# Software-pipelining the mixer groups across three weight chunks, and splitting the hi/lo cut of the mixer outputs between the Vector and GpSimd engines

A Trainium2 kernel in raw Bass, reviewed for correctness before it was run.

## The reference

~~~python
import math
import jax
import jax.numpy as jnp
from jax import lax
import numpy as np
D_MODEL = 2048
BATCH = 1
SEQ = 256
DEPTH = 1
CHUNK = 64
SSM_EXPAND = 2
D_INNER = SSM_EXPAND * D_MODEL
SSM_HEAD_DIM = 64
SSM_HEADS = D_INNER // SSM_HEAD_DIM
SSM_GROUPS = 8
SSM_STATE = 128
CONV_K = 4
CONV_DIM = D_INNER + 2 * SSM_GROUPS * SSM_STATE
ATT_HEAD_DIM = 64
ATT_HEADS = D_MODEL // ATT_HEAD_DIM
ATT_KV_HEADS = 8
WINDOW = 128
WINDOW_CHUNKS = WINDOW // CHUNK
REL_BUCKETS = 32
REL_MAX_DIST = 128
D_FF = 4 * D_MODEL
EPS = 1e-6
Z_OFF = 0
XBC_OFF = Z_OFF + D_INNER
DT_OFF = XBC_OFF + CONV_DIM
Q_OFF = DT_OFF + SSM_HEADS
K_OFF = Q_OFF + ATT_HEADS * ATT_HEAD_DIM
V_OFF = K_OFF + ATT_KV_HEADS * ATT_HEAD_DIM
GA_OFF = V_OFF + ATT_KV_HEADS * ATT_HEAD_DIM
GB_OFF = GA_OFF + D_MODEL
IN_COLS = GB_OFF + D_MODEL
kernel_name = 'hybrid_ssd_swa_sink_encoder'
def _rmsnorm(x, w):
    x32 = x.astype(jnp.float32)
    y = x32 * lax.rsqrt(jnp.mean(x32 * x32, axis=-1, keepdims=True) + EPS)
    return (y * w.astype(jnp.float32)).astype(x.dtype)
def _gated_group_rmsnorm(y, z, w):
    b, t, _ = y.shape
    g = (y * jax.nn.silu(z)).astype(jnp.float32).reshape(b, t, SSM_GROUPS, -1)
    g = g * lax.rsqrt(jnp.mean(g * g, axis=-1, keepdims=True) + EPS)
    return (g.reshape(b, t, -1) * w.astype(jnp.float32)).astype(y.dtype)
def _causal_depthwise_conv(u, w, bias):
    out = lax.conv_general_dilated(
        u, w[:, None, :].astype(u.dtype), window_strides=(1,),
        padding=[(CONV_K - 1, 0)], dimension_numbers=('NWC', 'WIO', 'NWC'),
        feature_group_count=u.shape[-1])
    return out + bias.astype(u.dtype)
def _t5_bucket(rel):
    nb = REL_BUCKETS // 2
    ret = (rel > 0).astype(np.int32) * nb
    n = np.abs(rel)
    max_exact = nb // 2
    large = max_exact + (np.log(np.maximum(n, 1) / max_exact)
                         / np.log(REL_MAX_DIST / max_exact) * (nb - max_exact)).astype(np.int32)
    large = np.minimum(large, nb - 1)
    return (ret + np.where(n < max_exact, n, large)).astype(np.int32)
def _shift_chunks(t, n):
    if n == 0:
        return t
    nc = t.shape[1]
    pad = [(0, 0)] * t.ndim
    pad[1] = (n, 0)
    return jnp.pad(t, pad)[:, :nc]
def _ssd(xh, dt, A, Bm, Cm, d_skip):
    b, T, H, P = xh.shape
    L = CHUNK
    nc = T // L
    G = SSM_GROUPS
    E = H // G
    N = Bm.shape[-1]
    x_ = xh.reshape(b, nc, L, G, E, P)
    dt_ = dt.reshape(b, nc, L, G, E)
    Bc = Bm.reshape(b, nc, L, G, N)
    Cc = Cm.reshape(b, nc, L, G, N)
    a = dt_ * A.reshape(G, E)
    a_cs = jnp.cumsum(jnp.moveaxis(a, 2, -1), axis=-1)
    xdt = x_ * dt_[..., None]
    causal = np.tril(np.ones((L, L), dtype=bool))
    seg = a_cs[..., :, None] - a_cs[..., None, :]
    decay = jnp.exp(jnp.where(causal, seg, -jnp.inf))
    cb = jnp.einsum('bclgn,bcsgn->bcgls', Cc, Bc)
    y_diag = jnp.einsum('bcgls,bcgels,bcsgep->bclgep', cb, decay, xdt)
    def step(state, inp):
        B_c, C_c, xdt_c, acs_c = inp
        y_off = jnp.einsum('blgn,bgepn,bgel->blgep', C_c, state, jnp.exp(acs_c))
        w_end = jnp.exp(acs_c[..., -1:] - acs_c)
        state = (state * jnp.exp(acs_c[..., -1])[..., None, None]
                 + jnp.einsum('blgn,bgel,blgep->bgepn', B_c, w_end, xdt_c))
        return state, y_off
    init = jnp.zeros((b, G, E, P, N), jnp.float32)
    mv = lambda t: jnp.moveaxis(t, 1, 0)
    _, y_off = lax.scan(step, init, (mv(Bc), mv(Cc), mv(xdt), mv(a_cs)))
    y = y_diag + jnp.moveaxis(y_off, 0, 1) + x_ * d_skip.reshape(G, E)[:, :, None]
    return y.reshape(b, T, H * P)
def _swa_sinks(q, k, v, sinks, rel_bias):
    b, T, _ = q.shape
    L = CHUNK
    nc = T // L
    W = WINDOW_CHUNKS
    KV = ATT_KV_HEADS
    G = ATT_HEADS // KV
    d = ATT_HEAD_DIM
    qc = q.reshape(b, nc, L, KV, G, d)
    kc = k.reshape(b, nc, L, KV, d)
    vc = v.reshape(b, nc, L, KV, d)
    k_band = jnp.concatenate([_shift_chunks(kc, W - 1 - i) for i in range(W)], axis=2)
    v_band = jnp.concatenate([_shift_chunks(vc, W - 1 - i) for i in range(W)], axis=2)
    s = jnp.einsum('bcqkgd,bcskd->bckgqs', qc, k_band).astype(jnp.float32) * (d ** -0.5)
    s = s + rel_bias
    key_chunk = np.arange(nc)[:, None] - (W - 1) + np.arange(W * L)[None, :] // L
    valid = key_chunk >= 0
    s = jnp.where(valid[None, :, None, None, None, :], s, -jnp.inf)
    sink = sinks.astype(jnp.float32).reshape(KV, G)[None, None, :, :, None]
    m = jnp.maximum(s.max(axis=-1), sink)
    p = jnp.exp(s - m[..., None])
    denom = p.sum(axis=-1) + jnp.exp(sink - m)
    probs = (p / denom[..., None]).astype(v.dtype)
    o = jnp.einsum('bckgqs,bcskd->bcqkgd', probs, v_band)
    return o.reshape(b, T, KV * G * d)
def setup_inputs(seed: int = 0) -> dict:
    key = jax.random.key(seed)
    ks = jax.random.split(key, 20)
    f32 = jnp.float32
    def nrm(k, shape, fan_in):
        return jax.random.normal(k, shape, f32) * (fan_in ** -0.5)
    x = jax.random.normal(ks[0], (BATCH, SEQ, D_MODEL), f32)
    rel_table = jax.random.normal(ks[1], (REL_BUCKETS, ATT_HEADS), f32) * 0.5
    norm1_w = 1.0 + 0.05 * jax.random.normal(ks[2], (DEPTH, D_MODEL), f32)
    w_in = nrm(ks[3], (DEPTH, D_MODEL, IN_COLS), D_MODEL)
    conv_w = nrm(ks[4], (DEPTH, CONV_K, CONV_DIM), CONV_K)
    conv_b = 0.02 * jax.random.normal(ks[5], (DEPTH, CONV_DIM), f32)
    dt0 = jnp.exp(jax.random.uniform(ks[6], (DEPTH, SSM_HEADS), f32,
                                     math.log(1e-3), math.log(1e-1)))
    dt_bias = dt0 + jnp.log(-jnp.expm1(-dt0))
    a_log = jnp.log(jax.random.uniform(ks[7], (DEPTH, SSM_HEADS), f32, 1.0, 16.0))
    d_skip = 1.0 + 0.05 * jax.random.normal(ks[8], (DEPTH, SSM_HEADS), f32)
    ssm_norm_w = 1.0 + 0.05 * jax.random.normal(ks[9], (DEPTH, D_INNER), f32)
    sinks = 0.5 * jax.random.normal(ks[10], (DEPTH, ATT_HEADS), f32)
    w_proj_ssm = nrm(ks[11], (DEPTH, D_INNER, D_MODEL), D_INNER)
    w_proj_attn = nrm(ks[12], (DEPTH, ATT_HEADS * ATT_HEAD_DIM, D_MODEL), ATT_HEADS * ATT_HEAD_DIM)
    w_out = nrm(ks[13], (DEPTH, D_MODEL, D_MODEL), D_MODEL)
    norm2_w = 1.0 + 0.05 * jax.random.normal(ks[14], (DEPTH, D_MODEL), f32)
    w_up = nrm(ks[15], (DEPTH, D_MODEL, D_FF), D_MODEL)
    w_down = nrm(ks[16], (DEPTH, D_FF, D_MODEL), D_FF)
    final_norm_w = 1.0 + 0.05 * jax.random.normal(ks[17], (D_MODEL,), f32)
    return {'x': x, 'rel_table': rel_table, 'norm1_w': norm1_w, 'w_in': w_in,
            'conv_w': conv_w, 'conv_b': conv_b, 'dt_bias': dt_bias, 'a_log': a_log,
            'd_skip': d_skip, 'ssm_norm_w': ssm_norm_w, 'sinks': sinks,
            'w_proj_ssm': w_proj_ssm, 'w_proj_attn': w_proj_attn, 'w_out': w_out,
            'norm2_w': norm2_w, 'w_up': w_up, 'w_down': w_down,
            'final_norm_w': final_norm_w}
def reference(x, rel_table, norm1_w, w_in, conv_w, conv_b, dt_bias, a_log, d_skip,
              ssm_norm_w, sinks, w_proj_ssm, w_proj_attn, w_out, norm2_w, w_up,
              w_down, final_norm_w):
    b, T, _ = x.shape
    G, N = SSM_GROUPS, SSM_STATE
    qi = np.arange(CHUNK)[:, None]
    sj = np.arange(WINDOW_CHUNKS * CHUNK)[None, :]
    rel = sj - (WINDOW_CHUNKS - 1) * CHUNK - qi
    buckets = _t5_bucket(rel)
    rel_bias = rel_table[buckets].astype(jnp.float32)
    rel_bias = jnp.transpose(rel_bias, (2, 0, 1)).reshape(
        ATT_KV_HEADS, ATT_HEADS // ATT_KV_HEADS, CHUNK, WINDOW_CHUNKS * CHUNK)
    h = x
    for layer in range(DEPTH):
        u = _rmsnorm(h, norm1_w[layer])
        proj = u @ w_in[layer]
        z = proj[..., Z_OFF:XBC_OFF]
        xbc = proj[..., XBC_OFF:DT_OFF]
        dt_raw = proj[..., DT_OFF:Q_OFF]
        q = proj[..., Q_OFF:K_OFF]
        k = proj[..., K_OFF:V_OFF]
        v = proj[..., V_OFF:GA_OFF]
        gate_a = proj[..., GA_OFF:GB_OFF]
        gate_b = proj[..., GB_OFF:IN_COLS]
        xbc = jax.nn.silu(_causal_depthwise_conv(xbc, conv_w[layer], conv_b[layer]))
        xs = xbc[..., :D_INNER].reshape(b, T, SSM_HEADS, SSM_HEAD_DIM)
        Bm = xbc[..., D_INNER:D_INNER + G * N].reshape(b, T, G, N)
        Cm = xbc[..., D_INNER + G * N:].reshape(b, T, G, N)
        dt = jax.nn.softplus(dt_raw.astype(jnp.float32) + dt_bias[layer].astype(jnp.float32))
        A = -jnp.exp(a_log[layer].astype(jnp.float32))
        y_ssm = _ssd(xs, dt, A, Bm, Cm, d_skip[layer]).astype(h.dtype)
        y_ssm = _gated_group_rmsnorm(y_ssm, z, ssm_norm_w[layer])
        y_att = _swa_sinks(q, k, v, sinks[layer], rel_bias).astype(h.dtype)
        merged = (jax.nn.sigmoid(gate_a) * (y_ssm @ w_proj_ssm[layer])
                  + jax.nn.sigmoid(gate_b) * (y_att @ w_proj_attn[layer]))
        h = h + merged @ w_out[layer]
        u = _rmsnorm(h, norm2_w[layer])
        h = h + jnp.square(jax.nn.relu(u @ w_up[layer])) @ w_down[layer]
    return _rmsnorm(h, final_norm_w)
_drawn_inputs = setup_inputs
def setup_inputs(seed=0):
    import zlib
    import numpy as np
    out = dict(_drawn_inputs(seed))
    spreads = {}
    factors = {'conv_b': 4.045, 'd_skip': 9.565, 'sinks': 8.0}
    for name, (base, spread) in spreads.items():
        noise = np.random.default_rng([zlib.crc32(name.encode()), seed]).standard_normal(out[name].shape)
        drawn = base * np.exp(spread * noise) if base else spread * noise
        out[name] = jnp.asarray(drawn.astype(out[name].dtype))
    for name, factor in factors.items():
        out[name] = (out[name] * factor).astype(out[name].dtype)
    return out
~~~

## The kernel before

This version passed the check below.

Parts that the change does not touch are left out, as marked.

~~~python
from contextlib import ExitStack
import numpy as np
import concourse.bass as bass
from concourse import mybir
F32 = mybir.dt.float32
F32R = mybir.dt.float32r
ALU = mybir.AluOpType
ACT = mybir.ActivationFunctionType
AX = mybir.AxisListType
P = 128
T = 256
TB = T // P
D = 2048
DI = 4096
L = 64
NCH = T // L
SSM_H, SSM_G, NST = 64, 8, 128
HPG = SSM_H // SSM_G
ATT_H, KV, HD = 32, 8, 64
WIN = 2 * L
BUCKETS, MAX_DIST = 32, 128
DFF = 8192
EPS = 1e-6
Z_OFF = 0
XBC_OFF = DI
CONV_DIM = DI + 2 * SSM_G * NST
DT_OFF = XBC_OFF + CONV_DIM
Q_OFF = DT_OFF + SSM_H
K_OFF = Q_OFF + ATT_H * HD
V_OFF = K_OFF + KV * HD
GA_OFF = V_OFF + KV * HD
GB_OFF = GA_OFF + D
IN_COLS = GB_OFF + D
CW = 512
KT = D // P
KPU = 2
UPC = KT // KPU
RING = 4
UE = KPU * CW
MASKED = -1.0e30
CONV_T = CONV_DIM // P
C_CONVW = 0
C_CONVB = C_CONVW + 4 * CONV_T
C_N1 = C_CONVB + CONV_T
C_N2 = C_N1 + KT
C_SSMN = C_N2 + KT
C_SKIP = C_SSMN + DI // P
C_SINK = C_SKIP + DI // P
C_DTB = C_SINK + ATT_H
C_ALOG = C_DTB + 1
C_ALL = C_ALOG + 1
K_ID = 0
K_MASK = K_ID + P
SW = 3 * P
K_ONES = K_MASK + SW
K_ALL = K_ONES + P
LINE = 192
class Lin:
# ... lines 59 to 72 left out
    def val(self):
# ... lines 74 to 76 left out
        return v
def at(base, step, i):
    return Lin(base + step * i) if isinstance(i, int) else Lin(base).along(step, i)
def cut_at_off(i, size, off):
    return slice(off + i * size, off + (i + 1) * size) if isinstance(i, int) else bass.ds(i * size + off, size)
def cut_at(i, size):
    return slice(i * size, (i + 1) * size) if isinstance(i, int) else bass.ds(i * size, size)
class Chunk:
    def __init__(self, unit, units, number):
        self.unit = unit
        self.units = units
# ... lines 88 to 91 left out
DT_UNITS = 2
U_K = DT_UNITS
U_V, U_BC = U_K + UPC, U_K + 2 * UPC
U_Q = U_BC + 4 * UPC
U_X = U_Q + 4 * UPC
U_MERGE = U_X + 18 * UPC
MERGE_U = 5 * UPC
U_OUT = U_MERGE + 4 * MERGE_U - 2 * UPC
U_MLP = U_OUT + 4 * UPC
HALF_U = 8 * UPC + 4 * 2 * UPC
N_BC, N_Q, N_X, N_MERGE, N_OUT, N_MLP, HALF_N = 2, 6, 10, 28, 42, 46, 12
K_CHUNK, V_CHUNK = Chunk(Lin(U_K), UPC, Lin(0)), Chunk(Lin(U_V), UPC, Lin(1))
def q_chunk(j):
    return Chunk(at(U_Q, UPC, j), UPC, at(N_Q, 1, j))
def bc_chunk(j):
    return Chunk(at(U_BC, UPC, j), UPC, at(N_BC, 1, j))
def x_chunk(g):
    return Chunk(at(U_X, 2 * UPC, g), UPC, at(N_X, 2, g))
def z_chunk(g):
    return Chunk(at(U_X + UPC, 2 * UPC, g), UPC, at(N_X + 1, 2, g))
def ga_chunk(j):
    return Chunk(at(U_MERGE - 2 * UPC, MERGE_U, j), UPC, at(N_MERGE - 2, 4, j))
def gb_chunk(j):
    return Chunk(at(U_MERGE - UPC, MERGE_U, j), UPC, at(N_MERGE - 1, 4, j))
def ssm_chunk(j):
    return Chunk(at(U_MERGE, MERGE_U, j), 2 * UPC, at(N_MERGE, 4, j))
def att_chunk(j):
    return Chunk(at(U_MERGE + 2 * UPC, MERGE_U, j), UPC, at(N_MERGE + 1, 4, j))
def next_x(g):
    return Chunk(at(U_X + 2 * UPC, 2 * UPC, g), UPC, at(N_X + 2, 2, g))
def next_ga(j):
    return Chunk(at(U_MERGE + 3 * UPC, MERGE_U, j), UPC, at(N_MERGE + 2, 4, j))
def next_gb(j):
    return Chunk(at(U_MERGE + 4 * UPC, MERGE_U, j), UPC, at(N_MERGE + 3, 4, j))
def out_chunk(j):
    return Chunk(Lin(U_OUT + j * UPC), UPC, Lin(N_OUT + j))
def up_chunk(half, j, pair=None):
    unit = Lin(U_MLP + j * UPC).along(HALF_U, half)
    number = Lin(N_MLP + j).along(HALF_N, half)
    if pair is not None:
# ... lines 132 to 135 left out
def build(nc, x, w_in, w_ssm, w_att, w_out, w_up, w_down, rel_table, fnorm, cols_in, consts_in, onehot_in, out):
    decay_rows = nc.dram_tensor("decay_rows", (2, SSM_H, SW), F32).ap()
    bias_skew = nc.dram_tensor("bias_skew", (ATT_H, L, LINE), F32).ap()
    ctx = ExitStack()
    with ctx:
        def sb(name, shape, dt=F32, stack=ctx):
            return stack.enter_context(nc.sbuf_tensor(name, shape, dt))
        def sem(name):
            return ctx.enter_context(nc.semaphore(name))
# ... lines 145 to 203 left out
        acc = [ctx.enter_context(nc.psum_tensor(f"acc{n}", [P, 2, 512], F32)) for n in range(2)]
        mp = ctx.enter_context(nc.psum_tensor("mp", [P, 4, 512], F32))
# ... lines 206 to 220 left out
        dec_loaded, clamped, dec_exp, mix_ready = sem("dec_loaded"), sem("clamped"), sem("dec_exp"), sem("mix_ready")
        bias_loaded = sem("bias_loaded")
        scores_done, sm_step, shifted, exped = sem("scores_done"), sem("sm_step"), sem("shifted"), sem("exped")
        probs_ready, pT_done, pT_copied = sem("probs_ready"), sem("pT_done"), sem("pT_copied")
        pv_done, att_copied = sem("pv_done"), sem("att_copied")
        xT_done, xdt_ready, y_done, z_ready = sem("xT_done"), sem("xdt_ready"), sem("y_done"), sem("z_ready")
        gate_step, gated, squared, sumsq_done = sem("gate_step"), sem("gated"), sem("squared"), sem("sumsq_done")
        cb_step, fold_step, folded = sem("cb_step"), sem("fold_step"), sem("folded")
        gn_step, ms_ready, root_g_ready, y_out = sem("gn_step"), sem("ms_ready"), sem("root_g_ready"), sem("y_out")
        y_hi_done, y_lo_done = sem("y_hi_done"), sem("y_lo_done")
        qkv_ready, mg_step, mg_done = sem("qkv_ready"), sem("mg_step"), sem("mg_done")
        h_loaded, h_step, fw_loaded = sem("h_loaded"), sem("h_step"), sem("fw_loaded")
        relu_done, relu_sq, hT_hi_done, hT_lo_done = sem("relu_done"), sem("relu_sq"), sem("hT_hi_done"), sem("hT_lo_done")
        out_ready, stored = sem("out_ready"), sem("stored")
        def spread(ap, *dims):
            return bass.AP(ap.tensor, ap.offset, [list(ap.ap[0])] + [list(d) for d in dims])
        block = ctx.enter_context(nc.Block())
        @block.sync
        def _(sp):
# ... lines 240 to 242 left out
            sp.dma_start(consts[:, :], consts_in).then_inc(small_loaded, 16)
            def unit(n, src):
                slot = n.mod(RING)
                if n.c >= RING:
                    sp.wait_ge(lo_ready, (n + (1 - RING)).val())
                sp.dma_start(raw[:, slot, :].rearrange("p (k c) -> p k c", k=src.shape[1]), src).then_inc(loaded[slot], 16)
            def chunk(ch, w, col, row0=0):
                for u in range(ch.units):
                    r = row0 + u * KPU * P
# ... lines 252 to 254 left out
            for u in range(DT_UNITS):
                unit(Lin(u), w_in[u * (D // 2):(u + 1) * (D // 2), DT_OFF:DT_OFF + P].rearrange("(k p) c -> p k c", p=P))
            chunk(K_CHUNK, w_in, K_OFF)
            chunk(V_CHUNK, w_in, V_OFF)
            for j in range(4):
                chunk(bc_chunk(j), w_in, XBC_OFF + DI + j * CW)
            for j in range(4):
                chunk(q_chunk(j), w_in, Q_OFF + j * CW)
            chunk(x_chunk(0), w_in, XBC_OFF)
            with sp.Fori(0, SSM_G - 1) as g:
                chunk(z_chunk(g), w_in, g * CW + Z_OFF)
                chunk(next_x(g), w_in, g * CW + (XBC_OFF + CW))
            chunk(z_chunk(SSM_G - 1), w_in, Z_OFF + (SSM_G - 1) * CW)
            chunk(ga_chunk(0), w_in, GA_OFF)
            chunk(gb_chunk(0), w_in, GB_OFF)
            with sp.Fori(0, 3) as j:
                chunk(ssm_chunk(j), w_ssm, j * CW)
                chunk(att_chunk(j), w_att, j * CW)
                chunk(next_ga(j), w_in, j * CW + (GA_OFF + CW))
                chunk(next_gb(j), w_in, j * CW + (GB_OFF + CW))
            chunk(ssm_chunk(3), w_ssm, 3 * CW)
            chunk(att_chunk(3), w_att, 3 * CW)
# ... lines 277 to 288 left out
        @block.gpsimd
        def _(pool):
            pool.memset(kdup[:, :, 0:L], 0.0).then_inc(pads_ready, 1)
            pool.memset(v_win[0:L, 0, :], 0.0).then_inc(pads_ready, 1)
            pool.memset(xraw[:, :, 0:3], 0.0).then_inc(pads_ready, 1)
            def group_qkv(g):
                pool.tensor_copy(q_g[:, :, :], qatt[:, cut_at(g, 2), :]).then_inc(qkv_ready, 1)
                pool.tensor_copy(k_g[:, :], kdup[:, cut_at(g, 1), :].rearrange("p a t -> p (a t)")).then_inc(qkv_ready, 1)
                pool.tensor_copy(v_g[:, :, :], v_win[:, :, cut_at(g, HD)]).then_inc(qkv_ready, 1)
            def group(g):
                it = at(0, 1, g)
                pool.wait_ge(dec_exp, (it.times(2) + 2).val())
                pool.tensor_copy(cb_g[:, :], cbm[:, cut_at(g, 1), :].rearrange("p a t -> p (a t)")).then_inc(cb_step, 1)
                pool.wait_ge(cb_step, (it + 1).val())
                for k in range(2):
                    pool.tensor_tensor(dec[k][:, :, :], dec[k][:, :, :], spread(cb_g[:, :], (0, 4), (1, SW)), ALU.mult).then_inc(mix_ready, 1)
                pool.wait_ge(squared, (it + 1).val())
                pool.tensor_tensor(sq[:, 0:2, :], sq[:, 0:2, :], sq[:, 2:4, :], ALU.add).then_inc(fold_step, 1)
                pool.wait_ge(fold_step, (it + 1).val())
                pool.tensor_tensor(sq[:, 0, :], sq[:, 0, :], sq[:, 1, :], ALU.add).then_inc(folded, 1)
            pool.wait_ge(chunk_free[1], q_chunk(3).left.val())
            pool.wait_ge(cbm_ready, SSM_G)
            pool.wait_ge(kv_spread, 64)
            group_qkv(0)
            with pool.Fori(0, SSM_G - 1) as g:
                group(g)
                pool.wait_ge(pv_done, g + 1)
                group_qkv(g + 1)
            group(SSM_G - 1)
        @block.scalar
        def _(act):
            def cut(n, count, hooks=None):
                for u in range(count):
                    for hook in (hooks or {}).get(u, ()):
                        hook()
                    m = n + u
                    slot = m.mod(RING)
                    act.wait_ge(loaded[slot], (m.over(RING) + 1).times(16).val())
                    if m.c >= RING:
                        act.wait_ge(unit_used, (m + (1 - RING)).val())
                    act.activation(w_hi[:, slot, :], raw[:, slot, :], ACT.Copy).then_inc(hi_ready, 1)
            def wait_full(ch):
                act.wait_ge(unit_used, ch.end.val())
            def cut_chunk(ch, hooks=None):
                cut(ch.unit, ch.units, hooks)
            def statistics(r, src):
# ... lines 335 to 411 left out
            def queries_out(j):
                ch = q_chunk(j)
                wait_full(ch)
                act.activation(qatt[:, 4 * j:4 * j + 4, :], banks(ch), ACT.Copy, scale=HD ** -0.5).then_inc(chunk_free[ch.bank], 1)
            def conv_in(ch):
                wait_full(ch)
                act.activation(xraw[:, :, 3:3 + T], banks(ch), ACT.Copy).then_inc(chunk_free[ch.bank], 1)
# ... lines 419 to 427 left out
            cut_chunk(q_chunk(0), {3: [lambda: conv_in(bc_chunk(3))], 6: [lambda: conv_silu(Lin(3), bc[:, 12:16, :])]})
            for j in range(1, 4):
                cut_chunk(q_chunk(j), {3: [lambda: queries_out(j - 1)]})
            def first_loads():
                act.wait_ge(rows_stored, 32)
                load_decays(0)
                act.wait_ge(skew_stored, 16)
                load_bias(0)
            cut_chunk(x_chunk(0), {3: [lambda: queries_out(3)], 4: [first_loads]})
            def mixers(g, last):
                it = at(0, 1, g)
                z = z_chunk(g)
                def decay_clamp(k):
                    act.wait_ge(dec_loaded, at(64, 64, g).val())
                    for h in range(4):
                        for blk in range(TB):
                            s = tmcols[:, 2 + blk, cut_at(g * HPG + (4 * k + h), 1)]
                            lo, hi = (0, T) if blk == 0 else (T, SW)
                            ins = act.activation(dec[k][:, h, lo:hi], dec[k][:, h, lo:hi], ACT.Relu, bias=s, scale=-1.0)
                    ins.then_inc(clamped, 1)
                def decay_exp(k):
                    act.wait_ge(clamped, (it.times(2) + (k + 1)).val())
                    act.activation(dec[k][:, :, :], dec[k][:, :, :], ACT.Exp, scale=-1.0).then_inc(dec_exp, 1)
                def softmax_exp():
                    act.wait_ge(shifted, (it.times(2) + 2).val())
                    act.activation(smx[:, 1, :], smx[:, 1, :], ACT.Exp).then_inc(exped, 1)
                    act.activation(probs[:, :, :], probs[:, :, :], ACT.Exp).then_inc(exped, 1)
                def probsT_out():
                    act.wait_ge(pT_done, (it + 1).val())
                    act.activation(probsT[:, :, :], mp[:, 0:2, :], ACT.Copy).then_inc(pT_copied, 1)
                def z_silu():
                    wait_full(z)
                    act.activation(zs[:, :, :], banks(z), ACT.Silu).then_inc(chunk_free[1], 1)
                def square():
                    act.wait_ge(gated, (it + 1).val())
                    act.activation(sq, y32[:, cut_at(g, 4), :], ACT.Square).then_inc(squared, 1)
                def att_out():
                    act.wait_ge(pv_done, (it + 1).val())
                    act.activation(qatt[:, cut_at(g, 2), :], mp[:, 0, :].rearrange("p (j t) -> p j t", j=2),
                                   ACT.Copy).then_inc(att_copied, 1)
                def group_rstd():
                    act.wait_ge(ms_ready, (it + 1).val())
                    act.activation(rstd_g, ms_g, ACT.Sqrt).then_inc(root_g_ready, 1)
                def next_bias():
                    act.wait_ge(shifted, (it.times(2) + 2).val())
                    load_bias(g + 1)
                def next_decays():
                    act.wait_ge(y_done, (it + 1).val())
                    load_decays(g + 1)
                hooks = {0: [lambda: decay_clamp(0)], 1: [lambda: decay_clamp(1)],
                         2: [lambda: decay_exp(0), lambda: decay_exp(1)], 3: [lambda: conv_in(x_chunk(g))],
                         6: [lambda: conv_silu(it + 4, x_fm[:, :, :])], 8: [softmax_exp],
                         11: [probsT_out], 12: [z_silu], 13: [square], 14: [att_out], 15: [group_rstd]}
                if not last:
                    hooks[9] = [next_bias]
                    hooks[13] = [next_decays, square]
                cut(z.unit, 2 * UPC, hooks)
            with act.Fori(0, SSM_G - 1) as g:
                mixers(g, False)
            mixers(SSM_G - 1, True)
            def gate(ch, dst):
                wait_full(ch)
                act.activation(dst, acc[ch.bank][:, :, :], ACT.Sigmoid).then_inc(chunk_free[ch.bank], 1)
            def cut_y(part):
                if part == 0:
                    act.wait_ge(y_out, 4 * SSM_G)
                if part < 8:
                    dst, src = y_hi[:, cut_at(part, 4), :], y32[:, cut_at(part, 4), :]
                else:
                    dst, src = att_hi[:, cut_at(part - 8, 4), :], qatt[:, cut_at(part - 8, 4), :]
                act.activation(dst, src, ACT.Copy).then_inc(y_hi_done, 1)
            cut_chunk(gb_chunk(0), {3: [lambda: gate(ga_chunk(0), sga[:, :, :])] + [lambda p=p: cut_y(p) for p in range(0, 4)],
                                    5: [lambda p=p: cut_y(p) for p in range(4, 8)],
                                    7: [lambda p=p: cut_y(p) for p in range(8, 12)]})
            def merge_gates(j, last):
                cut_chunk(ssm_chunk(j), {3: [lambda: gate(gb_chunk(j), sgb[:, :, :])]})
                cut_chunk(att_chunk(j))
                if not last:
                    cut_chunk(next_ga(j))
                    def gate_a():
                        act.wait_ge(chunk_free[0], ssm_chunk(j).left.val())
                        gate(next_ga(j), sga[:, :, :])
                    def sgb_used():
                        act.wait_ge(mg_done, at(2, 2, j).val())
                    cut_chunk(next_gb(j), {3: [gate_a], 7: [sgb_used]})
            with act.Fori(0, 3) as j:
# ... lines 514 to 558 left out
        def _(dve):
            def cut(n, count, hooks=None):
                for u in range(count):
                    for hook in (hooks or {}).get(u, ()):
# ... lines 563 to 565 left out
                    dve.wait_ge(hi_ready, (m + 1).val())
                    dve.tensor_tensor(w_lo[:, slot, :], raw[:, slot, :], w_hi[:, slot, :], ALU.subtract).then_inc(lo_ready, 1)
            def wait_full(ch):
                dve.wait_ge(unit_used, ch.end.val())
            def cut_chunk(ch, hooks=None):
                cut(ch.unit, ch.units, hooks)
            def statistics(r, src, dst):
# ... lines 573 to 587 left out
            def stationary(r, wcol):
                for kp in range(KT // 2):
                    for j in range(2):
# ... lines 591 to 594 left out
                        dve.scalar_tensor_tensor(st_lo[:, k, :], src, scale, st_hi[:, k, :],
                                                 ALU.mult, ALU.subtract).then_inc(st_lo_done, 1)
            statistics(0, x_tm, x_tm)
            dve.wait_ge(small_loaded, 32)
# ... lines 599 to 622 left out
            def cumulate():
# ... lines 624 to 643 left out
                lower, upper = rows[:, 0:SW].rearrange("h (c l) -> h c l", l=L), rows[:, SW:2 * SW].rearrange("h (c l) -> h c l", l=L)
                def put(dst, c, add, last=False):
                    if c is None:
                        ins = dve.memset(dst, 0.0)
                    elif add is None:
                        ins = dve.tensor_copy(dst, acs[:, c, :])
                    else:
                        ins = dve.tensor_scalar(dst, acs[:, c, :], add, None, ALU.add)
                    ins.then_inc(dt_ready if last else dt_step, 1)
                for k, (c, add) in enumerate([(0, None), (1, tot[0]), (2, s01), (3, s012), (2, None), (3, tot[2])]):
                    put(lower[:, k, :], c, add)
# ... lines 655 to 662 left out
            def conv(k, tile0, ch):
                def half(t0):
                    def run():
                        if t0 == 0:
                            dve.wait_ge(chunk_free[ch.bank], ch.left.val())
                        base = k.times(15) + (4 * t0)
                        for tap in range(4):
                            for t in (t0, t0 + 1):
# ... lines 671 to 676 left out
                                else:
                                    dve.wait_ge(conv_step, (base + (2 * (tap - 1) + (t - t0) + 1)).val())
                                    ins = dve.scalar_tensor_tensor(xc[:, t, :], src, wcol, xc[:, t, :], ALU.mult, ALU.add)
                                ins.then_inc(conv_done if (tap, t) == (3, 3) else conv_step, 1)
                    return run
                return [half(0)], [half(2)]
# ... lines 683 to 685 left out
            a, b = conv(Lin(3), DI // P + 12, bc_chunk(3))
            cut_chunk(q_chunk(0), {4: a, 5: b})
            def mask_cb(g):
                dve.wait_ge(cb_done, g + 1)
                dve.tensor_tensor(cbm[:, g, :], mp[:, g % 4, 0:SW], mask, ALU.mult).then_inc(cbm_ready, 1)
            cut_chunk(q_chunk(1), {5: [lambda: mask_cb(0), lambda: mask_cb(1)], 6: [lambda: mask_cb(2), lambda: mask_cb(3)]})
            cut_chunk(q_chunk(2), {3: [lambda: mask_cb(4), lambda: mask_cb(5)], 4: [lambda: mask_cb(6), lambda: mask_cb(7)]})
            cut_chunk(q_chunk(3))
            cut_chunk(x_chunk(0))
            def mixers(g):
                it = at(0, 1, g)
                z = z_chunk(g)
                sm = it.times(7)
                pr = probs[:, :, :].rearrange("p b (h k) -> p (b h) k", k=WIN)
                mx, less, den, rec = (smx[:, n, :] for n in range(4))
                sk = spread(cols[:, cut_at_off(g, 4, C_SINK)], (1, 2), (0, TB), (2, 2))
                mx2 = mx.rearrange("p (e b t) -> p e b t", e=2, b=TB)
                def softmax_max():
                    dve.wait_ge(scores_done, (it + 1).val())
                    dve.wait_ge(bias_loaded, at(32, 32, g).val())
                    for e in range(2):
                        be = spread(bias_g[:, e, :], (0, TB), (2 * WIN, 2), (1, WIN))
# ... lines 708 to 711 left out
                    dve.memset(probs[0:L, :, 0:2 * WIN].rearrange("p e (t k) -> p e t k", t=2)[:, :, :, 0:L], MASKED).then_inc(sm_step, 1)
                    dve.wait_ge(sm_step, (sm + 2).val())
                    dve.tensor_reduce(mx, pr, AX.X, ALU.max).then_inc(sm_step, 1)
                    dve.wait_ge(sm_step, (sm + 3).val())
                    dve.tensor_tensor(mx2, mx2, sk, ALU.max).then_inc(sm_step, 1)
                def softmax_shift():
                    dve.wait_ge(sm_step, (sm + 4).val())
                    dve.tensor_tensor(less.rearrange("p (e b t) -> p e b t", e=2, b=TB), sk, mx2, ALU.subtract).then_inc(shifted, 1)
                    dve.tensor_tensor(pr, pr, spread(mx, (1, 8), (0, WIN)), ALU.subtract).then_inc(shifted, 1)
                def softmax_norm():
                    dve.wait_ge(exped, (it.times(2) + 2).val())
                    dve.tensor_reduce(den, pr, AX.X, ALU.add).then_inc(sm_step, 1)
                    dve.wait_ge(sm_step, (sm + 5).val())
                    dve.tensor_tensor(den, den, less, ALU.add).then_inc(sm_step, 1)
                    dve.wait_ge(sm_step, (sm + 6).val())
                    dve.reciprocal(rec, den).then_inc(sm_step, 1)
                    dve.wait_ge(sm_step, (sm + 7).val())
                    dve.tensor_tensor(pr, pr, spread(rec, (1, 8), (0, WIN)), ALU.mult).then_inc(probs_ready, 1)
                def times_dt():
                    dve.wait_ge(xT_done, (it + 1).val())
                    for blk in range(TB):
                        dts = spread(tmcols[:, blk, cut_at(g, HPG)], (1, HPG), (0, HD))
                        dve.tensor_tensor(xdt[:, blk, :].rearrange("p (h d) -> p h d", d=HD),
                                          mp[:, 2 + blk, :].rearrange("p (h d) -> p h d", d=HD), dts, ALU.mult).then_inc(xdt_ready, 1)
                yg = y32[:, cut_at(g, 4), :]
                def add_skip():
                    dve.wait_ge(y_done, (it + 1).val())
                    dve.wait_ge(silu_done, (it + 5).val())
                    for t in range(4):
                        src = mp[:, 2 + t // 2, (t % 2) * T:(t % 2 + 1) * T]
                        dve.scalar_tensor_tensor(yg[:, t, :], x_fm[:, t, :], cols[:, cut_at(g * 4 + (C_SKIP + t), 1)], src,
                                                 ALU.mult, ALU.add).then_inc(gate_step, 1)
                def gate():
                    dve.wait_ge(chunk_free[1], z.left.val())
                    dve.wait_ge(gate_step, at(4, 4, g).val())
                    dve.tensor_tensor(yg, yg, zs[:, :, :], ALU.mult).then_inc(gated, 1)
                def mean_square():
                    dve.wait_ge(sumsq_done, (it + 1).val())
                    dve.tensor_scalar(ms_g, mp[:, 1, 0:T], 1.0 / (4 * P), EPS, ALU.mult, ALU.add).then_inc(ms_ready, 1)
                def normalise():
                    gn = it.times(5)
                    y0, ms, t_ = rstd_g, ms_g, sq[:, 0, :]
# ... lines 754 to 759 left out
                    dve.wait_ge(gn_step, (gn + 3).val())
                    dve.tensor_scalar(t_, t_, -0.5, 1.5, ALU.mult, ALU.add).then_inc(gn_step, 1)
                    dve.wait_ge(gn_step, (gn + 4).val())
                    dve.tensor_tensor(t_, y0, t_, ALU.mult).then_inc(gn_step, 1)
                    dve.wait_ge(gn_step, (gn + 5).val())
                    for t in range(4):
                        dve.scalar_tensor_tensor(yg[:, t, :], yg[:, t, :], cols[:, cut_at(g * 4 + (C_SSMN + t), 1)], t_,
                                                 ALU.mult, ALU.mult).then_inc(y_out, 1)
                a, b = conv(it + 4, g * 4, x_chunk(g))
                cut(z.unit, 2 * UPC, {4: a, 5: b, 6: [softmax_max], 7: [softmax_shift],
                                      8: [times_dt], 9: [softmax_norm], 12: [add_skip], 13: [gate], 15: [mean_square]})
                normalise()
            with dve.Fori(0, SSM_G - 1) as g:
                mixers(g)
            mixers(SSM_G - 1)
            def cut_y(part):
                dve.wait_ge(y_hi_done, part + 1)
                lo, full, hi, s = (y_lo, y32, y_hi, cut_at(part, 4)) if part < 8 else (att_lo, qatt, att_hi, cut_at(part - 8, 4))
                dve.tensor_tensor(lo[:, s, :], full[:, s, :], hi[:, s, :], ALU.subtract).then_inc(y_lo_done, 1)
            cut_chunk(gb_chunk(0), {4: [lambda p=p: cut_y(p) for p in range(0, 4)],
                                    6: [lambda p=p: cut_y(p) for p in range(4, 8)]})
            for p in range(8, 12):
                cut_y(p)
            def merge(j, last):
                ssm, att = ssm_chunk(j), att_chunk(j)
                def mcols(b):
                    return merged[:, b, cut_at(j, CW)]
                def ssm_part():
                    wait_full(ssm)
                    dve.wait_ge(chunk_free[0], ssm.turn.val())
                    for b in range(TB):
                        dve.tensor_tensor(mcols(b), acc[0][:, b, :], sga[:, b, :], ALU.mult).then_inc(mg_step if b == 0 else chunk_free[0], 1)
                def att_part():
                    wait_full(att)
                    dve.wait_ge(chunk_free[1], att.turn.val())
                    for b in range(TB):
                        dve.tensor_tensor(sgb[:, b, :], acc[1][:, b, :], sgb[:, b, :], ALU.mult).then_inc(mg_step if b == 0 else chunk_free[1], 1)
                    dve.wait_ge(chunk_free[0], ssm.left.val())
                    dve.wait_ge(chunk_free[1], att.left.val())
# ... lines 799 to 813 left out
            def add_to_h(ch, j):
                wait_full(ch)
                for b in range(TB):
                    hs = h_tm[:, b, j * CW:(j + 1) * CW]
                    dve.tensor_tensor(hs, hs, acc[ch.bank][:, b, :], ALU.add).then_inc(h_step if b == 0 else chunk_free[ch.bank], 1)
            cut(out_chunk(0).unit + RING, UPC - RING)
            dve.wait_ge(h_loaded, 32)
# ... lines 821 to 825 left out
            def cut_h(half, j, pair=None):
                q = Lin(j).along(8, half)
                tiles = cut_at(j, 4)
                if pair is not None:
                    q = q.along(2, pair)
                    tiles = bass.ds(pair * 8 + 4 * j, 4)
                def run():
                    dve.wait_ge(hT_hi_done, (q + 1).val())
                    dve.tensor_tensor(hT_lo[:, tiles, :], relu2[:, :, :], hT_hi[:, tiles, :], ALU.subtract).then_inc(hT_lo_done, 1)
                return {6: [run]}
            with dve.Fori(0, 2) as half:
# ... lines 837 to 851 left out
        def _(pe):
            def start_chunk(ch):
                if ch.turn.c > 0:
                    pe.wait_ge(chunk_free[ch.bank], ch.turn.val())
            def token_major(ch, hi, lo, hooks=None):
                nk = ch.units * KPU
                start_chunk(ch)
                for u in range(ch.units):
# ... lines 860 to 873 left out
                    mm.then_inc(unit_used, 1)
            def feature_major(ch, hooks=None):
                start_chunk(ch)
                for u in range(ch.units):
# ... lines 878 to 914 left out
            pe.wait_ge(table_loaded, 32)
            pe.matmul(mp[0:ATT_H, 3, 0:LINE], relt_sb, onehot_sb, start=True, stop=True).then_inc(line_done, 1)
            feature_major(K_CHUNK)
            def dt_transposes():
# ... lines 919 to 929 left out
            def cb_products(groups):
                def run():
                    pe.wait_ge(silu_done, 4)
                    pe.wait_ge(tmcols_ready, 1)
                    pe.wait_ge(line_copied, 1)
                    for g in groups:
                        if g >= 4:
                            pe.wait_ge(cbm_ready, g - 3)
                        b_, c_ = bc[:, g, :], bc[:, SSM_G + g, :]
                        pe.matmul(mp[:, g % 4, 0:T], b_[:, 0:P], c_, start=True, stop=True)
                        pe.matmul(mp[:, g % 4, T:SW], b_[:, P:T], c_[:, P:T], start=True, stop=True).then_inc(cb_done, 1)
                return [run]
            feature_major(q_chunk(1), {1: cb_products(range(4)), 6: cb_products(range(4, 8))})
            feature_major(q_chunk(2))
            feature_major(q_chunk(3))
            feature_major(x_chunk(0))
            pe.wait_ge(cbm_ready, SSM_G)
            def mixers(g, last):
                it = at(0, 1, g)
                def scores_ready():
                    pe.wait_ge(qkv_ready, at(3, 3, g).val())
                def scores():
                    for b in range(TB):
                        for h in range(4):
                            ps = slice((h % 2) * HD, (h % 2 + 1) * HD)
                            for e in range(2):
                                c = 2 * b + e
# ... lines 957 to 959 left out
                    mm.then_inc(scores_done, 1)
                def x_transposes():
                    pe.wait_ge(silu_done, (it + 5).val())
                    for blk in range(TB):
                        for t in range(4):
                            mm = pe.transpose(mp[:, 2 + blk, t * P:(t + 1) * P], x_fm[:, t, blk * P:(blk + 1) * P], ident)
                    mm.then_inc(xT_done, 1)
                def p_transposes():
                    pe.wait_ge(probs_ready, (it + 1).val())
                    for b in range(TB):
# ... lines 970 to 972 left out
                    mm.then_inc(pT_done, 1)
                def ssd():
                    pe.wait_ge(xdt_ready, at(2, 2, g).val())
                    pe.wait_ge(mix_ready, at(2, 2, g).val())
                    for h in range(HPG):
                        t, hp = h // 2, slice((h % 2) * HD, (h % 2 + 1) * HD)
# ... lines 979 to 983 left out
                    mm.then_inc(y_done, 1)
                def weighted_values():
                    pe.wait_ge(pT_copied, (it + 1).val())
                    for c in range(NCH):
                        for e in range(2):
                            o = mp[e * HD:(e + 1) * HD, 0, :].rearrange("p (t q) -> p t q", t=2)[:, :, c * L:(c + 1) * L]
                            pt = probsT[:, e, :].rearrange("p (b t q) -> p b t q", b=2, t=2)[:, c // 2, :, (c % 2) * L:(c % 2 + 1) * L]
                            mm = pe.matmul(o, v_g[:, c, :], pt, start=True, stop=True)
                    mm.then_inc(pv_done, 1)
                def sums_of_squares():
                    pe.wait_ge(folded, (it + 1).val())
                    pe.matmul(mp[:, 1, 0:T], ones, sq[:, 0, :], start=True, stop=True).then_inc(sumsq_done, 1)
                feature_major(z_chunk(g), {0: [scores_ready], 1: [scores], 4: [x_transposes], 7: [p_transposes]})
                hooks = {0: [ssd], 2: [weighted_values], 4: [sums_of_squares]}
                if last:
                    token_major(ga_chunk(0), st_hi, st_lo, hooks)
                else:
                    feature_major(next_x(g), hooks)
                pe.wait_ge(att_copied, (it + 1).val())
                pe.wait_ge(ms_ready, (it + 1).val())
            with pe.Fori(0, SSM_G - 1) as g:
                mixers(g, False)
            mixers(SSM_G - 1, True)
            token_major(gb_chunk(0), st_hi, st_lo)
            pe.wait_ge(y_lo_done, 12)
            def merge(j, last):
                token_major(ssm_chunk(j), y_hi, y_lo)
                token_major(att_chunk(j), att_hi, att_lo)
                if not last:
                    token_major(next_ga(j), st_hi, st_lo)
                    token_major(next_gb(j), st_hi, st_lo)
            with pe.Fori(0, 3) as j:
                merge(j, False)
            merge(3, True)
            pe.wait_ge(mg_done, 8)
            transposes(1, merged)
# ... lines 1020 to 1023 left out
            with pe.Fori(0, 2) as half:
# ... lines 1025 to 1027 left out
                def all_h():
                    pe.wait_ge(hT_lo_done, at(8, 8, half).val())
                pe.wait_ge(hT_lo_done, at(7, 8, half).val())
                for j in range(4):
                    token_major(down_chunk(half, j), hT_hi, hT_lo, {14: [all_h]} if j == 0 else None)
# ... lines 1033 to 1040 left out
def kernel(x, rel_table, norm1_w, w_in, conv_w, conv_b, dt_bias, a_log, d_skip, ssm_norm_w, sinks,
# ... lines 1042 to 1069 left out
    for name, a in given.items():
        a = np.ascontiguousarray(a)
        arrays[f"in_{name}"] = a
        args.append(nc.dram_tensor(f"in_{name}", a.shape, mybir.dt.from_np(a.dtype), kind="ExternalInput").ap())
    args.append(nc.dram_tensor("out_0", (T, D), F32, kind="ExternalOutput").ap())
# ... lines 1075 to 1078 left out
~~~

## The change

Each SSM/attention group used to finish inside its z chunk and the following x chunk. Its steps are now laid out over 24 unit places, so the tail of group g (mean square, root, normalise) overlaps the head of group g+1 during the next z chunk. `part` selects the steps of one chunk and `joined` merges the tail of one group with the head of the next. At the end, GpSimd computes `att_lo`, and TensorE starts the first SSM projection slice by slice instead of waiting for all twelve cuts.

~~~diff
--- before.py
+++ after.py
@@ -116,10 +116,18 @@
 def ssm_chunk(j):
     return Chunk(at(U_MERGE, MERGE_U, j), 2 * UPC, at(N_MERGE, 4, j))
 def att_chunk(j):
     return Chunk(at(U_MERGE + 2 * UPC, MERGE_U, j), UPC, at(N_MERGE + 1, 4, j))
+def is_last(g):
+    return isinstance(g, int) and g == SSM_G - 1
 def next_x(g):
     return Chunk(at(U_X + 2 * UPC, 2 * UPC, g), UPC, at(N_X + 2, 2, g))
+def next_z(g):
+    return Chunk(at(U_X + 3 * UPC, 2 * UPC, g), UPC, at(N_X + 3, 2, g))
+def part(steps, first):
+    return {place - first: run for place, run in steps.items() if first <= place < first + UPC}
+def joined(a, b):
+    return {u: a.get(u, []) + b.get(u, []) for u in sorted({*a, *b})}
 def next_ga(j):
     return Chunk(at(U_MERGE + 3 * UPC, MERGE_U, j), UPC, at(N_MERGE + 2, 4, j))
 def next_gb(j):
     return Chunk(at(U_MERGE + 4 * UPC, MERGE_U, j), UPC, at(N_MERGE + 3, 4, j))
@@ -226,9 +234,9 @@
         xT_done, xdt_ready, y_done, z_ready = sem("xT_done"), sem("xdt_ready"), sem("y_done"), sem("z_ready")
         gate_step, gated, squared, sumsq_done = sem("gate_step"), sem("gated"), sem("squared"), sem("sumsq_done")
         cb_step, fold_step, folded = sem("cb_step"), sem("fold_step"), sem("folded")
         gn_step, ms_ready, root_g_ready, y_out = sem("gn_step"), sem("ms_ready"), sem("root_g_ready"), sem("y_out")
-        y_hi_done, y_lo_done = sem("y_hi_done"), sem("y_lo_done")
+        y_hi_done, y_lo_done, att_lo_done = sem("y_hi_done"), sem("y_lo_done"), sem("att_lo_done")
         qkv_ready, mg_step, mg_done = sem("qkv_ready"), sem("mg_step"), sem("mg_done")
         h_loaded, h_step, fw_loaded = sem("h_loaded"), sem("h_step"), sem("fw_loaded")
         relu_done, relu_sq, hT_hi_done, hT_lo_done = sem("relu_done"), sem("relu_sq"), sem("hT_hi_done"), sem("hT_lo_done")
         out_ready, stored = sem("out_ready"), sem("stored")
@@ -260,12 +268,12 @@
                 chunk(bc_chunk(j), w_in, XBC_OFF + DI + j * CW)
             for j in range(4):
                 chunk(q_chunk(j), w_in, Q_OFF + j * CW)
             chunk(x_chunk(0), w_in, XBC_OFF)
+            chunk(z_chunk(0), w_in, Z_OFF)
             with sp.Fori(0, SSM_G - 1) as g:
-                chunk(z_chunk(g), w_in, g * CW + Z_OFF)
                 chunk(next_x(g), w_in, g * CW + (XBC_OFF + CW))
-            chunk(z_chunk(SSM_G - 1), w_in, Z_OFF + (SSM_G - 1) * CW)
+                chunk(next_z(g), w_in, g * CW + (Z_OFF + CW))
             chunk(ga_chunk(0), w_in, GA_OFF)
             chunk(gb_chunk(0), w_in, GB_OFF)
             with sp.Fori(0, 3) as j:
                 chunk(ssm_chunk(j), w_ssm, j * CW)
@@ -314,8 +322,12 @@
                 group(g)
                 pool.wait_ge(pv_done, g + 1)
                 group_qkv(g + 1)
             group(SSM_G - 1)
+            for p in range(4):
+                pool.wait_ge(y_hi_done, 8 + p + 1)
+                s = cut_at(p, 4)
+                pool.tensor_tensor(att_lo[:, s, :], qatt[:, s, :], att_hi[:, s, :], ALU.subtract).then_inc(att_lo_done, 1)
         @block.scalar
         def _(act):
             def cut(n, count, hooks=None):
                 for u in range(count):
@@ -433,9 +445,9 @@
                 load_decays(0)
                 act.wait_ge(skew_stored, 16)
                 load_bias(0)
             cut_chunk(x_chunk(0), {3: [lambda: queries_out(3)], 4: [first_loads]})
-            def mixers(g, last):
+            def group(g):
                 it = at(0, 1, g)
                 z = z_chunk(g)
                 def decay_clamp(k):
                     act.wait_ge(dec_loaded, at(64, 64, g).val())
@@ -473,19 +485,21 @@
                     load_bias(g + 1)
                 def next_decays():
                     act.wait_ge(y_done, (it + 1).val())
                     load_decays(g + 1)
-                hooks = {0: [lambda: decay_clamp(0)], 1: [lambda: decay_clamp(1)],
-                         2: [lambda: decay_exp(0), lambda: decay_exp(1)], 3: [lambda: conv_in(x_chunk(g))],
+                steps = {0: [lambda: decay_clamp(0)], 1: [lambda: decay_clamp(1)], 3: [lambda: conv_in(x_chunk(g))],
+                         4: [lambda: decay_exp(0)], 5: [lambda: decay_exp(1)],
                          6: [lambda: conv_silu(it + 4, x_fm[:, :, :])], 8: [softmax_exp],
-                         11: [probsT_out], 12: [z_silu], 13: [square], 14: [att_out], 15: [group_rstd]}
-                if not last:
-                    hooks[9] = [next_bias]
-                    hooks[13] = [next_decays, square]
-                cut(z.unit, 2 * UPC, hooks)
+                         12: [z_silu], 13: [probsT_out], 14: [att_out], 15: [square], 18: [group_rstd]}
+                if not is_last(g):
+                    steps[9] = [next_bias]
+                    steps[13] = [probsT_out, next_decays]
+                return steps
+            cut_chunk(z_chunk(0), part(group(0), 0))
             with act.Fori(0, SSM_G - 1) as g:
-                mixers(g, False)
-            mixers(SSM_G - 1, True)
+                cut_chunk(next_x(g), part(group(g), UPC))
+                cut_chunk(next_z(g), joined(part(group(g), 2 * UPC), part(group(g + 1), 0)))
+            cut_chunk(ga_chunk(0), part(group(SSM_G - 1), UPC))
             def gate(ch, dst):
                 wait_full(ch)
                 act.activation(dst, acc[ch.bank][:, :, :], ACT.Sigmoid).then_inc(chunk_free[ch.bank], 1)
             def cut_y(part):
@@ -495,11 +509,14 @@
                     dst, src = y_hi[:, cut_at(part, 4), :], y32[:, cut_at(part, 4), :]
                 else:
                     dst, src = att_hi[:, cut_at(part - 8, 4), :], qatt[:, cut_at(part - 8, 4), :]
                 act.activation(dst, src, ACT.Copy).then_inc(y_hi_done, 1)
-            cut_chunk(gb_chunk(0), {3: [lambda: gate(ga_chunk(0), sga[:, :, :])] + [lambda p=p: cut_y(p) for p in range(0, 4)],
-                                    5: [lambda p=p: cut_y(p) for p in range(4, 8)],
-                                    7: [lambda p=p: cut_y(p) for p in range(8, 12)]})
+            cut_chunk(gb_chunk(0), joined(part(group(SSM_G - 1), 2 * UPC), {
+                3: [lambda: gate(ga_chunk(0), sga[:, :, :])],
+                4: [lambda: cut_y(0), lambda: cut_y(1)], 5: [lambda: cut_y(2), lambda: cut_y(3)],
+                6: [lambda: cut_y(4), lambda: cut_y(5)], 7: [lambda: cut_y(6), lambda: cut_y(7)]}))
+            for p in range(8, 12):
+                cut_y(p)
             def merge_gates(j, last):
                 cut_chunk(ssm_chunk(j), {3: [lambda: gate(gb_chunk(j), sgb[:, :, :])]})
                 cut_chunk(att_chunk(j))
                 if not last:
@@ -691,9 +708,9 @@
             cut_chunk(q_chunk(1), {5: [lambda: mask_cb(0), lambda: mask_cb(1)], 6: [lambda: mask_cb(2), lambda: mask_cb(3)]})
             cut_chunk(q_chunk(2), {3: [lambda: mask_cb(4), lambda: mask_cb(5)], 4: [lambda: mask_cb(6), lambda: mask_cb(7)]})
             cut_chunk(q_chunk(3))
             cut_chunk(x_chunk(0))
-            def mixers(g):
+            def group(g):
                 it = at(0, 1, g)
                 z = z_chunk(g)
                 sm = it.times(7)
                 pr = probs[:, :, :].rearrange("p b (h k) -> p (b h) k", k=WIN)
@@ -717,15 +734,16 @@
                 def softmax_shift():
                     dve.wait_ge(sm_step, (sm + 4).val())
                     dve.tensor_tensor(less.rearrange("p (e b t) -> p e b t", e=2, b=TB), sk, mx2, ALU.subtract).then_inc(shifted, 1)
                     dve.tensor_tensor(pr, pr, spread(mx, (1, 8), (0, WIN)), ALU.subtract).then_inc(shifted, 1)
-                def softmax_norm():
+                def softmax_sum():
                     dve.wait_ge(exped, (it.times(2) + 2).val())
                     dve.tensor_reduce(den, pr, AX.X, ALU.add).then_inc(sm_step, 1)
                     dve.wait_ge(sm_step, (sm + 5).val())
                     dve.tensor_tensor(den, den, less, ALU.add).then_inc(sm_step, 1)
                     dve.wait_ge(sm_step, (sm + 6).val())
                     dve.reciprocal(rec, den).then_inc(sm_step, 1)
+                def softmax_scale():
                     dve.wait_ge(sm_step, (sm + 7).val())
                     dve.tensor_tensor(pr, pr, spread(rec, (1, 8), (0, WIN)), ALU.mult).then_inc(probs_ready, 1)
                 def times_dt():
                     dve.wait_ge(xT_done, (it + 1).val())
@@ -765,22 +783,24 @@
                     for t in range(4):
                         dve.scalar_tensor_tensor(yg[:, t, :], yg[:, t, :], cols[:, cut_at(g * 4 + (C_SSMN + t), 1)], t_,
                                                  ALU.mult, ALU.mult).then_inc(y_out, 1)
                 a, b = conv(it + 4, g * 4, x_chunk(g))
-                cut(z.unit, 2 * UPC, {4: a, 5: b, 6: [softmax_max], 7: [softmax_shift],
-                                      8: [times_dt], 9: [softmax_norm], 12: [add_skip], 13: [gate], 15: [mean_square]})
-                normalise()
+                return {4: a, 5: b, 6: [softmax_max], 7: [softmax_shift], 9: [times_dt], 10: [softmax_sum], 11: [softmax_scale],
+                        13: [add_skip], 14: [gate], 18: [mean_square], 19: [normalise]}
+            cut_chunk(z_chunk(0), part(group(0), 0))
             with dve.Fori(0, SSM_G - 1) as g:
-                mixers(g)
-            mixers(SSM_G - 1)
-            def cut_y(part):
-                dve.wait_ge(y_hi_done, part + 1)
-                lo, full, hi, s = (y_lo, y32, y_hi, cut_at(part, 4)) if part < 8 else (att_lo, qatt, att_hi, cut_at(part - 8, 4))
-                dve.tensor_tensor(lo[:, s, :], full[:, s, :], hi[:, s, :], ALU.subtract).then_inc(y_lo_done, 1)
-            cut_chunk(gb_chunk(0), {4: [lambda p=p: cut_y(p) for p in range(0, 4)],
-                                    6: [lambda p=p: cut_y(p) for p in range(4, 8)]})
-            for p in range(8, 12):
-                cut_y(p)
+                cut_chunk(next_x(g), part(group(g), UPC))
+                cut_chunk(next_z(g), joined(part(group(g), 2 * UPC), part(group(g + 1), 0)))
+            cut_chunk(ga_chunk(0), part(group(SSM_G - 1), UPC))
+            def cut_y(p):
+                dve.wait_ge(y_hi_done, p + 1)
+                s = cut_at(p, 4)
+                dve.tensor_tensor(y_lo[:, s, :], y32[:, s, :], y_hi[:, s, :], ALU.subtract).then_inc(y_lo_done, 1)
+            cut_chunk(gb_chunk(0), joined(part(group(SSM_G - 1), 2 * UPC), {
+                5: [lambda: cut_y(0), lambda: cut_y(1)], 6: [lambda: cut_y(2), lambda: cut_y(3)],
+                7: [lambda: cut_y(4), lambda: cut_y(5)]}))
+            cut_y(6)
+            cut_y(7)
             def merge(j, last):
                 ssm, att = ssm_chunk(j), att_chunk(j)
                 def mcols(b):
                     return merged[:, b, cut_at(j, CW)]
@@ -943,9 +963,9 @@
             feature_major(q_chunk(2))
             feature_major(q_chunk(3))
             feature_major(x_chunk(0))
             pe.wait_ge(cbm_ready, SSM_G)
-            def mixers(g, last):
+            def group(g):
                 it = at(0, 1, g)
                 def scores_ready():
                     pe.wait_ge(qkv_ready, at(3, 3, g).val())
                 def scores():
@@ -992,23 +1012,22 @@
                     mm.then_inc(pv_done, 1)
                 def sums_of_squares():
                     pe.wait_ge(folded, (it + 1).val())
                     pe.matmul(mp[:, 1, 0:T], ones, sq[:, 0, :], start=True, stop=True).then_inc(sumsq_done, 1)
-                feature_major(z_chunk(g), {0: [scores_ready], 1: [scores], 4: [x_transposes], 7: [p_transposes]})
-                hooks = {0: [ssd], 2: [weighted_values], 4: [sums_of_squares]}
-                if last:
-                    token_major(ga_chunk(0), st_hi, st_lo, hooks)
-                else:
-                    feature_major(next_x(g), hooks)
-                pe.wait_ge(att_copied, (it + 1).val())
-                pe.wait_ge(ms_ready, (it + 1).val())
+                def banks_read():
+                    pe.wait_ge(att_copied, (it + 1).val())
+                    pe.wait_ge(ms_ready, (it + 1).val())
+                return {0: [scores_ready], 1: [scores], 5: [x_transposes], 8: [p_transposes], 9: [ssd], 11: [weighted_values],
+                        14: [sums_of_squares], 16: [banks_read]}
+            feature_major(z_chunk(0), part(group(0), 0))
             with pe.Fori(0, SSM_G - 1) as g:
-                mixers(g, False)
-            mixers(SSM_G - 1, True)
+                feature_major(next_x(g), part(group(g), UPC))
+                feature_major(next_z(g), joined(part(group(g), 2 * UPC), part(group(g + 1), 0)))
+            token_major(ga_chunk(0), st_hi, st_lo, part(group(SSM_G - 1), UPC))
             token_major(gb_chunk(0), st_hi, st_lo)
-            pe.wait_ge(y_lo_done, 12)
             def merge(j, last):
-                token_major(ssm_chunk(j), y_hi, y_lo)
+                token_major(ssm_chunk(j), y_hi, y_lo, {2 * p: [lambda p=p: pe.wait_ge(y_lo_done, p + 1)] for p in range(8)})
+                pe.wait_ge(att_lo_done, 4)
                 token_major(att_chunk(j), att_hi, att_lo)
                 if not last:
                     token_major(next_ga(j), st_hi, st_lo)
                     token_major(next_gb(j), st_hi, st_lo)
~~~

## The check

The check is the build for the chip, then a run in the instruction-level simulator with its race detector on. The run must end, and the outputs must be finite and agree with the reference within bounds. The ways it can end:

A. it passes
B. a data race: two accesses to the same memory (SBUF, PSUM or DRAM) that nothing orders, a PSUM bank conflict among them
C. a semaphore race: a wait that different increments can meet, or an increment or clear that is not ordered with a wait and can change what the wait sees
D. deadlock or hang: instructions wait on each other for ever, whether the build finds the cycle, the simulator stops, or the run times out
E. NaN or inf turns up in an output or on the way
F. wrong values: finite, but they differ from the reference by more than the check allows
G. a read of memory that was never written or still holds another tile's data, or an access out of bounds
H. the build refuses the kernel: no space, an operand or instruction that the hardware rules do not allow, or a check of the builder such as low-precision accumulation
I. the chip stops the program with an error

## The review, before the run

Here V is the first unit of `next_x(g)` and U = V+8 is the first unit of `next_z(g)`.

**Ring deadlock (highest risk).** ScalarE may cut unit m once `unit_used` reaches m-3, so it runs up to four units past a stalled TensorE.
- PE at V waits `probs_ready`, set by DVE `softmax_scale` at V+3. That needs cuts V to V+2, which are allowed. Its `exped` comes from ACT at V.
- PE at V+3 waits `pT_copied`, set by ACT at V+5. That needs V+4 cut and `unit_used` >= V+1, which holds. `next_decays`, in the same hook list, needs `y_done` from PE at V+1.
- PE at V+6 waits `folded`, then Pool, then ACT `square` at V+7, then DVE `gate` at V+6. ACT needs only V+6 cut, hence `unit_used` >= V+3.
- PE at U waits `ms_ready`, set by DVE at U+2. Cuts U and U+1 need `unit_used` >= U-2, and PE has reached U. The ACT hooks there are `decay_clamp(g+1)`, whose DMA was issued at V+5.
- DVE `normalise` at U+3 waits `root_g_ready` from ACT at U+2.
- In the gb chunk, ACT `cut_y(0)` at unit 4 needs `y_out` = 32 from DVE at unit 3. DVE `cut_y(0)` at unit 5 follows it.

No cycle was found.

**PSUM `mp`.** The PE order is unchanged.
- Banks 0 and 1: `banks_read` at place 16 precedes `scores(g+1)` at place 17. `joined` puts the old group's list first, and with `scores(g+1)` one unit later `att_copied` and `ms_ready` still guard the overwrite.
- Banks 2 and 3: `x_transposes(g+1)` waits `silu_done`. That follows `conv_done(g+1)`, which DVE issues after `add_skip(g)`, and `gate` waits on its `gate_step`.
- The last group has no `banks_read`. The next `mp` writes visible are the later `transposes(1, merged)`, behind `mg_done`. `att_out(7)` reaches PE through `y_hi_done`, Pool and `att_lo_done`.

No two engines share a bank × quadrant unordered, which is the collision rule of the Trainium skill's "PSUM — Partial Sum Buffer".

**Buffers reused across groups.**
- `dec` reloads only after `y_done`.
- `sq`: `square(g+1)` waits `gated(g+1)`, after `normalise(g)` on DVE.
- `ms_g`/`rstd_g` chain through `ms_ready` and `root_g_ready`.
- `zs` is rewritten after `square(g)` has waited `gated`.
- `x_fm` is rewritten after `conv_done(g+1)`.
- `probs` and `probsT` are guarded by `y_done` and `pT_done`.
- `conv_in(g+1)` at U+3 was already unordered with `normalise(g)` before, so hidden aliasing there would have failed earlier.

**Counts.** `sm_step` stays at 7 per group, `gn_step` at 5, and `dec_loaded` at 64. `next_z` is unit U_X+24+16g and number 13+2g, which equals `z_chunk(g+1)` and bank 1. The stream x0, z0, x1 … z7, ga, gb agrees on all engines. For trip g=6, `group(g+1)` supplies only places 0 to 7 of group 7. The literal group 7 omits `next_bias` and `next_decays`.

**Tail split.** `y_hi_done` runs to 12. DVE consumes 1 to 8 and Pool 9 to 12. Slice p holds tiles 4p to 4p+3, which are units 2p and 2p+1. The hook `{2 * p: ... y_lo_done, p+1}` therefore matches, and in later trips it is already satisfied. `att_lo_done` = 4 precedes every `att_chunk`. All of Pool's operands are SBUF, so its lack of a PSUM port (the Trainium skill's "GPSIMD Engine Reference") does not matter.

**Numerics.** The arithmetic is the same; only the engine for `att_lo` changes.

**Least trusted place.** Pool's `att_lo` subtraction deserves the least trust. PE's old wait for `y_lo_done` at 12, ahead of the ssm chunk, used to order the `qatt` reads before `merged` is written. Now `ssm_part(0)` waits for the end of the ssm chunk but not for Pool's `att_lo`, while PE waits `att_lo_done` after that chunk. If `merged` shared bytes with `qatt`, Pool's read would race. The allocation is not shown. A rough budget (48 KiB ring, 32 KiB stationary, 48 KiB `y32`/`qatt`, about 72 KiB for `y_hi`, `att_hi`, gates and `merged`) fits if the lo parts are in place, so that sharing is not required.

Smaller doubts are a leftover wait for `y_lo_done` >= 12 in unshown code, register use by the `g + 1` expressions, and Pool's output dtype. `load_bias(g + 1)` and `group_qkv(g + 1)` already used such expressions.

Chances: A 81%, B 6%, C 1%, D 4%, E 1%, F 2%, G 1%, H 4%, I 0%.

Forecast: A

## The result

The version passed the check.

## Which parts matter

Each of these was run through the same check:

- the change without its part at lines 264 to 318 (from `with sp.Fori(0, SSM_G - 1) as g:`) of the kernel before: deadlocked ("DeadlockException: Deadlock detected! / simulate(): machine quiescent with 7 timeline(s) still parked — deadlock: /   core 0 I-11670: parked on SemWait { wait: SyncWait { sync_type: semaphore, id: 96, ant_name: Some("barrier_Pool_Activation_PE_DVE_SP_gather"), wait_mode: sem_ge_imm, wait_value: Some(4), wait_reg: None }, receive_overhead_ns: 8 }")

## Why

**The one run that decides a part.** With lines 264 to 318 left out, the version deadlocked. That part holds two edits: the new order of the SP loop, and Pool's four `att_lo` subtractions.

The SP edit does not change the stream. The old loop sends z0, x1, z1, x2 … x7, and then z7 after the loop. The new one sends z0 and then the pairs (x1, z1) … (x7, z7), which is the same list.

What remains is Pool. In code order, PE runs `ssm_chunk(0)` and then reaches `pe.wait_ge(att_lo_done, 4)`. The only printed increment of that semaphore is in Pool's loop, after `group(SSM_G - 1)`. Without that loop Pool runs on to the end and PE waits for ever. The tool text names only a barrier gather wait, so that PE is the first to stick is read from the code.

**Ring slack.** ScalarE cuts unit m only when `unit_used` is at least m-3. If PE is held before the matmuls of unit u (its hooks are taken to run there; those lines are left out), units up to u+3 can still be cut, so a hook at u+4 is reachable and one at u+5 is not. The places fit:
- `p_transposes` at place 8 needs `softmax_scale` at 11. The limit is 12, which makes this the tightest pair.
- `weighted_values` at 11 needs `probsT_out` at 13. The limit is 15.
- `sums_of_squares` at 14 needs `square` at 15 and `gate` at 14.
- `banks_read` at 16 needs `mean_square` at 18. The limit is 20.

Moving `softmax_scale` to place 13 would make DVE cut a unit that ScalarE may not yet cut while PE waits for `probs_ready`: a deadlock (not run).

**PSUM banks across groups.** Banks 0 and 1 are read by `att_out` and `mean_square` of group g and then, by inference since the output lines of `scores` are left out, overwritten by `scores` of g+1. `banks_read` falls on unit 0 of `next_z(g)` and `scores` on unit 1, so both waits come first. Had `scores` been at place 0, the order within `joined`'s list would have decided (not run).

The last group's `banks_read` is never placed, because `token_major(gb_chunk(0), st_hi, st_lo)` takes no hooks. No later write to `mp` is printed; `transposes(1, merged)`, whose body is left out, comes after `pe.wait_ge(mg_done, 8)`.

**Shared work buffers.** `normalise` of g uses `sq[:, 0, :]` during `next_z(g)`. ScalarE's next `square` waits for `gated` of g+1, which DVE raises after `normalise` in its own order. `dec` is loaded again only after `y_done`, through `next_decays`.

**The tail.** `y_hi_done` reaches 12: eight from the `y_hi` cuts and four from the `att_hi` cuts. Pool waits for 9 to 12 with `pool.wait_ge(y_hi_done, 8 + p + 1)`. Slice p of `y_lo` holds tiles 4p to 4p+3, which are units 2p and 2p+1, so the hook at `2 * p` waits for `p + 1`. The `att_hi` and `att_lo` reads both sit behind `att_lo_done` at 4.

**Not settled.** The allocations are left out, so whether `merged` shares bytes with `qatt` cannot be read here. On that point the passing run adds that the race detector reported nothing and that the outputs agreed. No run isolates the ring places or the `joined` order.

## On a chip

The simulator pass leaves open how long Pool's `att_lo` subtractions take beside DVE's own two-input subtractions, and so how long PE stands at `att_lo_done`. The Trainium skill's "SBUF — State Buffer" says that a DVE instruction with two SBUF inputs and a GpSimd instruction that reads SBUF exclude each other on a shared port; this concerns time, and nothing shown points to wrong values.

## The review in hindsight

The forecast was right. The main step was the ring argument: it set four PE waits (`probs_ready`, `pT_copied`, `folded`, `ms_ready`) against the DVE, ScalarE or Pool places that answer them, using the bound that ScalarE "runs up to four units past a stalled TensorE". The second was the tail count, with `y_hi_done` at 12, DVE taking 1 to 8, Pool 9 to 12, and units 2p and 2p+1 per slice. It also listed one stream for all engines, x0, z0, x1 … z7, ga, gb; the old SP loop emits that same stream, which lets the left-out run be read as the loss of Pool's loop.

One weak step is the memory argument under the least trusted place. The "rough budget" adds up sizes of buffers that are not printed, and it concludes only that sharing between `merged` and `qatt` is not required. It does not close the question, and the review says that the allocation is not shown. The review also gave no margin for the tightest pair, `p_transposes` at 8 against `softmax_scale` at 11, although its own bound puts the limit at 12.

## What to carry to other kernels

When steps of a software pipeline are moved between places, write down for each wait the place of the waiter and the place of the engine that answers it, and compare the gap with what the ring lets the feeding engines run ahead. When work moves to another engine under a new semaphore, check that the increments and the wait are in the change together: here the waiting side without lines 264 to 318 deadlocked. A reordered loop may still emit the same stream, so list its sequence before giving it blame or credit.
